# A change to a kernel

A Trainium2 kernel in raw Bass for eight cores. Each change is traced through the code before it is run; then its result is given, and at the end why.

## The inputs

From the reference program:

~~~python
D_MODEL = 2048
BATCH = 4
SEQ = 2048
DEPTH = 1
DEC_BATCH = 8
DEC_SEQ = 8
PAST_LEN = 16384
PAGE_SIZE = 128
N_HEADS_A = 8
HEAD_DIM = 128
D_ATTN = N_HEADS_A * HEAD_DIM
D_CONV = D_MODEL - D_ATTN
CONV_WIDTH = 31
DILATED_PATTERNS = ((128, 1), (512, 4), (2048, 16))
MAX_WINDOW = max(w for w, _ in DILATED_PATTERNS)
BAND_BLOCK = 128
D_FF = 4 * D_MODEL
D_IN = 3 * D_ATTN + 2 * D_CONV
LN_EPS = 1e-5
DN_ALPHA = (2 * DEPTH) ** 0.25
DN_BETA = (8 * DEPTH) ** -0.25
ATTN_SCALE = HEAD_DIM ** -0.5
kernel_name = 'hymba_dilated_attn_conformer_conv_decode_step'
def setup_inputs(seed: int = 0) -> dict:
    key = jax.random.key(seed)
    ks = jax.random.split(key, 18)
    n_buf = min(MAX_WINDOW, PAST_LEN)
    nrm = lambda k, shape, scale: jax.random.normal(k, shape, jnp.float32) * scale
    return {
        'x_prompt': nrm(ks[0], (BATCH, SEQ, D_MODEL), 1.0),
        'x_sample': nrm(ks[1], (DEC_BATCH, DEC_SEQ, D_MODEL), 1.0),
        'cache_k': nrm(ks[2], (DEPTH, DEC_BATCH, n_buf, N_HEADS_A, HEAD_DIM), 1.0),
        'cache_v': nrm(ks[3], (DEPTH, DEC_BATCH, n_buf, N_HEADS_A, HEAD_DIM), 1.0),
        'state_conv': nrm(ks[4], (DEPTH, DEC_BATCH, CONV_WIDTH - 1, D_CONV), 0.5),
        'w_in': nrm(ks[5], (DEPTH, D_MODEL, D_IN), D_MODEL ** -0.5),
        'w_dw': nrm(ks[6], (DEPTH, CONV_WIDTH, D_CONV), CONV_WIDTH ** -0.5),
        'b_dw': nrm(ks[7], (DEPTH, D_CONV), 0.02),
        'ln_conv_g': 1.0 + nrm(ks[8], (DEPTH, D_CONV), 0.02),
        'ln_conv_b': nrm(ks[9], (DEPTH, D_CONV), 0.02),
        'w_out': nrm(ks[10], (DEPTH, D_ATTN + D_CONV, D_MODEL), (D_ATTN + D_CONV) ** -0.5 * DN_BETA),
        'ln1_g': 1.0 + nrm(ks[11], (DEPTH, D_MODEL), 0.02),
        'ln1_b': nrm(ks[12], (DEPTH, D_MODEL), 0.02),
        'w_up': nrm(ks[13], (DEPTH, D_MODEL, D_FF), D_MODEL ** -0.5),
        'w_down': nrm(ks[14], (DEPTH, D_FF, D_MODEL), D_FF ** -0.5 * DN_BETA),
        'ln2_g': 1.0 + nrm(ks[15], (DEPTH, D_MODEL), 0.02),
        'ln2_b': nrm(ks[16], (DEPTH, D_MODEL), 0.02),
    }
~~~

## The kernel

This version passes the check below. Parts that the changes do not touch are left out, as marked.

~~~python
import numpy as np
import concourse.bass as bass
import concourse.mybir as mybir
from concourse.bass_utils import run_bass_kernel_spmd
F32 = mybir.dt.float32
BF16 = mybir.dt.bfloat16
AF = mybir.ActivationFunctionType
ALU = mybir.AluOpType
D = 2048
NP = 1024
NS = 8
NT = NP + NS
DIN = 5120
DFF = 8192
ALPHA = float(2.0 ** 0.25)
# ... lines 16 to 37 left out
    def up(self, name, *event, by=1):
        self.count[name] = self.count.get(name, 0) + by
        self.table[(name,) + event] = self.count[name]
        return self.sem(name), by
    def up16(self, name, *event):
        return self.up(name, *event, by=16)
    def at(self, name, *event):
        return 1 if self.known is None else self.known[(name,) + event]
# ... lines 46 to 48 left out
    def wait_ge(self, name, *event):
        value = self.marks.at(name, *event)
        if self.seen.get(name, 0) < value:
            self.seen[name] = value
            self.h.wait_ge(self.marks.sem(name), value)
def conv_order():
    order = [(0, j) for j in range(7)]
# ... lines 56 to 64 left out
def att_order():
# ... lines 66 to 69 left out
    steps, later, wo = [], [], 0
    for n in range(len(items) + 3):
# ... lines 72 to 96 left out
            wo += 1
        while later and later[0][0] <= n:
# ... lines 99 to 105 stand in the diff
PRODUCT = {"M2": ("X2", "B11"), "M4": ("A22", "TC"), "M1": ("X1", "TA"), "M5": ("X5", "B22"), "M3": ("A11", "TB"),
           "M7": ("X7", "TE"), "M6": ("X6", "TD")}
TEMPS = ("C21", "C22", "C11", "C12")
def weight_order():
    order = [("up0", 0, p) for p in range(4)] + [("U", 1, 0)] + [("D", 0, i) for i in range(4)]
    for b in range(1, 7):
# ... lines 112 to 114 left out
        order += [("D", b, i) for i in range(4)]
    return order + [("up7", 7, p) for p in range(4)] + [("dn7", 7, i) for i in range(4)]
# ... lines 117 to 122 stand in the diff
        ks = (2 * k2, 2 * k2 + 1)
        out += [("sub", t, k) for k in ks] + [("mul", t, k) for k in ks]
        out += [("hT", t, c) for k in ks for c in range(4 * k, 4 * k + 4)]
    return out
def back_order():
# ... lines 128 to 164 stand in the diff
            else:
                steps += [[("hsum", "TD"), ("hsum", "TE")], [("hsum", "TA")], [("hsum", "TC")], [], [],
# ... lines 167 to 171 left out
        kind, b, p = WORDER[s]
# ... lines 173 to 235 left out
    return steps
# ... lines 237 to 247 stand in the diff
            bank[s] = (2 * (u % 4), 2)
# ... lines 249 to 253 left out
def front_banks():
    order = [("gl", ch, ti, x) for ch in range(1, 8) for ti in range(3) for x in "ag"]
# ... lines 256 to 262 left out
    bank = {g: (6 + i) % 8 for i, g in enumerate(order)}
# ... lines 264 to 279 left out
def _build(nc, M):
    def din(name, shape):
# ... lines 282 to 288 stand in the diff
    woutP_d = din("woutP", [16, 128, 2048])
    wupP_d = din("wupP", [32, 128, 4096])
# ... lines 291 to 307 left out
    ks_d = dout("ks", [2040, 1024])
# ... lines 309 to 315 stand in the diff
    cur = [base]
    def region(nbytes):
        o = cur[0]
        cur[0] += (nbytes + 31) // 32 * 32
# ... lines 320 to 333 stand in the diff
        t = at(name, so[0], shape, dt)
        so[0] += (nbytes + 31) // 32 * 32
# ... lines 336 to 347 left out
    so[0] = SM + 7200
# ... lines 349 to 357 stand in the diff
    u_ext = at("u_ext", CV + 18784, [128, 8, 1092], BF16)
    cacc = at("cacc", CV, [128, 8, CE], F32)
# ... lines 360 to 364 left out
    KT = at("KT", KTO, [128, 8, 2048], BF16)
    VN = at("VN", VNO, [128, 16, 1024], BF16)
    vst = [at("vst%d" % i, SL + 16384 + i * 1024, [128, 256], F32) for i in range(4)]
# ... lines 368 to 375 stand in the diff
    EP = [at("EP%d" % i, TMP + i * 1024, [128, 512], BF16) for i in range(6)]
# ... lines 377 to 401 stand in the diff
    ATT = att_order()
# ... lines 403 to 405 left out
        if kind in ("S", "sS", "sO", "sT"):
            S_BANK[(kind, key[0])] = len(S_BANK) % 4
    N_OF = {tuple(s[2:]): s[1] for s in ATT if s[0] == "S"}
    def ps(bank, n, p=128):
        return banks[bank][:p, :n]
# ... lines 411 to 506 left out
    def sp_front(sp):
        sp.h.dma_start(out=pch, in_=pch_d).then_inc(*M.up16("pch", 0))
        sp.h.dma_start(out=lnT, in_=lnT_d).then_inc(*M.up16("lnT", 0))
        sp.wait_ge("u", 7, 2)
        sp.h.dma_start(out=convT_d, in_=u32).then_inc(*M.up16("convT", "last"))
# ... lines 512 to 521 left out
        for hp in range(4):
            for tt in range(8, 17):
# ... lines 524 to 531 left out
                if tt == 15:
                    sp.h.dma_start(out=vscr_v[:, :, hp * 256:hp * 256 + 256], in_=VN[:, :, hp * 256:hp * 256 + 256]) \
                        .then_inc(*M.up16("vscr%d" % hp, 0))
        for vi in range(4):
            M.up("vst%d" % vi, "last", by=0)
    def v16_load(sp, hp):
# ... lines 538 to 541 left out
            sp.wait_ge("att", "pv", N_OF[(2 * hp - 3, 1, 5)])
# ... lines 543 to 550 stand in the diff
        for kind, *key in ATT:
# ... lines 552 to 556 left out
    def pe_front(pe):
        held = {}
        def take(bank):
            if bank in held:
                pe.wait_ge(*held[bank])
        def group(out, pairs, event):
            n = len(pairs)
            for i, (l, r) in enumerate(pairs):
                mm = pe.h.matmul(out, l, r, start=(i == 0), stop=(i == n - 1))
            mm.then_inc(*M.up("pj", *event))
        for c in range(16):
            for j in range(2):
                pe.wait_ge("half%d%d" % (j, c // 8), 0)
                pe.wait_ge("xo%d" % (c // 2), 0)
                for ti, (t0, n) in enumerate(XT3):
                    mm = pe.h.matmul(ps(3 * j + ti, n), slots[:, j, c, :], xo[:, c, t0:t0 + n],
# ... lines 573 to 638 left out
        def take(bank):
            if bank in held:
                pe.wait_ge(*held[bank])
# ... lines 642 to 755 left out
        act.h.mul(out=lnA, in_=lnT[:, 0:2, :], mul=ALPHA).then_inc(*M.up("lnA", 0))
# ... lines 757 to 782 left out
        act.h.copy(out=u6c, in_=u_ext[:, 6, :]).then_inc(*M.up("u6c", 0))
# ... lines 784 to 800 left out
        order = [(q, ch) for q in range(3) for ch in range(8)]
# ... lines 802 to 812 left out
                        act.h.mul(out=S1[:, c0:c0 + cn], in_=ps(FB[("st", q, 0)], cn), mul=1.0 / 1024.0) \
# ... lines 814 to 943 left out
        for q, (t0, n) in enumerate(CT3):
# ... lines 945 to 952 left out
            dve.h.scalar_tensor_tensor(out=Q1[:, t0:t0 + n], in0=ps(FB[("st", q, 1)], n), scalar=1.0 / 1024.0,
                                       in1=csq[i % 2][:, :n], op0=ALU.mult, op1=ALU.subtract) \
                .then_inc(*M.up("cv", q))
        for q, (t0, n) in enumerate(CT3):
# ... lines 957 to 976 left out
    def dve_att(dve):
        for kind, *key in ATT:
# ... lines 979 to 1004 left out
            elif kind == "sO":
# ... lines 1006 to 1014 left out
                dve.h.tensor_scalar(out=ao_s[0:8, (h % 4) * 128:(h % 4 + 1) * 128], in0=o[0:8, 0:128],
# ... lines 1016 to 1022 stand in the diff
    def w_buf(s):
# ... lines 1024 to 1027 left out
        kind, b, p = WORDER[s]
# ... lines 1029 to 1033 left out
    COPY = {"M2": "C22", "M4": "C11", "M5": "C12"}
    FREED = {"M1": "g", "M3": "k3", "M7": "g7", "M6": "k6"}
    U_STEPS = [s for s, w in enumerate(WORDER) if w[0] == "U"]
    def xs(s):
        return U_STEPS.index(s) % 2
# ... lines 1039 to 1053 stand in the diff
        k = 4 * (4 * (b - 1) + p) + TEMPS.index(q) - 5
        if k < 0:
            return "hid", 0, 3, "C22"
# ... lines 1057 to 1069 stand in the diff
            if dc > 1:
                pool.wait_ge("lnQ", x, t, dc - 1)
            pool.h.tensor_tensor(out=Q[:, :n], in0=Q[:, :n], in1=g[:, :n], op=ALU.add) \
                .then_inc(*M.up("lnQ", x, t, dc))
        for kind, *key in BACK:
# ... lines 1075 to 1081 stand in the diff
                    square_sum("L", t, i, ln2[t % 2][1], tmp[SQ2.index((i, t)) % 2], TL[t][1])
            elif kind == "wp":
# ... lines 1084 to 1090 stand in the diff
                    pool.wait_ge(*w_done(N_RING - 5 if s < N_RING + 7 else N_RING - 1))
                stage, b, p = WORDER[s]
                src = (wupP_d if stage in ("up0", "U", "up7") else wdnP_d)[4 * b + p]
                pool.h.dma_start(out=buf, in_=src.rearrange("p (q n) -> p q n", q=4)).then_inc(*M.up16(name, "w", s))
            elif kind == "ws" and key[1] > 0:
                s, x = key
                r, name = w_buf(s)
# ... lines 1098 to 1104 stand in the diff
                        .then_inc(*M.up("wsP", s, 2))
                else:
# ... lines 1107 to 1109 left out
    def sp_back(sp):
        for kind, *key in BACK:
            if kind == "xr":
# ... lines 1113 to 1119 stand in the diff
                sp.wait_ge("bk", "Ux", 6, 3, "M6")
                for i in range(2):
                    sp.wait_ge("hsave%d" % i, 0)
                    sp.h.dma_start(out=(cB[0] if i == 0 else oA[1]).rearrange("p c n -> p (c n)"), in_=hscr_d[i]) \
                        .then_inc(*M.up16("hload%d" % i, 0))
            elif kind == "copy":
                i, b = key
                sp.wait_ge("bk", "dn", b, 3, 2)
# ... lines 1128 to 1138 left out
        sp.wait_ge("copy", "last")
        sp.wait_ge("yout", "last")
    def pe_back(pe, held):
        def take(bank, n=2):
            for b in range(bank, bank + n):
                if b in held:
                    pe.wait_ge(*held[b])
        def hold(bank, n, event):
            for b in range(bank, bank + n):
                held[b] = event
# ... lines 1149 to 1167 stand in the diff
            if w in ("X5", "X2"):
# ... lines 1169 to 1177 left out
        for step in BACK:
            kind, key = step[0], step[1:]
# ... lines 1180 to 1192 stand in the diff
                s, f2 = fc % 4, fc // 4
# ... lines 1194 to 1200 stand in the diff
                hold(b, nb, ("rl0",) + key)
            elif kind == "Ux":
                blk, p, x = key
# ... lines 1204 to 1210 stand in the diff
                wide(b, [(wt[:, c, :], H[h][:, c, :]) for c in range(8)], step)
                hold(b, nb, ("cp", blk, p, x) if x in COPY else ("ud", blk, p, FREED[x]))
            elif kind == "dn":
                blk, dc, t = key
                j, h2 = dc % 8, dc // 8
                s = WSTEP[("D", blk, j // 2)]
                b, nb = BB[step]
# ... lines 1218 to 1222 left out
                for p in range(4):
                    for q in ("C11", "C12", "C21", "C22"):
                        pe.wait_ge("hid", blk, p, q)
                    for f2 in range(2):
                        mm = pe.h.matmul(ps(b, n), w[:, (1, 0, 3, 2)[2 * h2 + f2], j % 2, p, :],
                                         hid[(4 * blk + p) % 5][:, f2, t0:t0 + n], start=(k == 0), stop=(k == 7))
                        k += 1
                mm.then_inc(*M.up("bk", *step))
                hold(b, 1, ("acc",) + step)
            elif kind == "up7":
                fc, t = key
                s, f2 = N_RING + fc % 4, fc // 4
                b, nb = BB[step]
                take(b, nb)
                pe.wait_ge(w_buf(s)[1], "w", s)
# ... lines 1238 to 1246 stand in the diff
                dc = DC7[i]
                s, u, h2 = N_RING + 4 + dc % 8 // 2, dc % 2, dc // 8
                b, nb = BB[step]
                take(b, nb)
# ... lines 1251 to 1259 stand in the diff
                t0, n = TL[t]
                if i == 0:
                    take(6, 1)
                pe.wait_ge("acc", "dn7", i, t)
                mm = pe.h.matmul(ps(6, n), ones2, acc[:, DC7[i], t0:t0 + n], start=(i == 0), stop=(i == 15))
                if i == 15:
                    mm.then_inc(*M.up("bk", "statL", t, 0))
                    hold(6, 1, ("mean", "statL", t))
            elif kind in ("stat", "statL"):
# ... lines 1269 to 1275 stand in the diff
                    b, nb = 6 if i == 0 else BB[step][0] if two_banks else 7, 2 if two_banks else 1
                    take(b, nb)
                    pe.wait_ge("ones2", 0)
                    pe.wait_ge(("lnS", "lnQ")[i], x, t, 15)
                    if two_banks:
                        wide(b, [(ones2, src)], (kind, t, i))
                    else:
                        pe.h.matmul(ps(b, n), ones2, src[:, :n], start=True, stop=True) \
                            .then_inc(*M.up("bk", kind, t, i))
                    hold(b, nb, ("mean" if i == 0 else "var", kind, t))
    def act_back(act):
        for step in BACK:
# ... lines 1288 to 1294 stand in the diff
                else:
# ... lines 1296 to 1310 stand in the diff
                act.wait_ge("lnv", kind, t)
                act.h.activation(out=Q[:, :n], in_=v[:, :n], func=AF.Exp, scale=-0.5).then_inc(*M.up("rs", kind, t))
# ... lines 1313 to 1337 stand in the diff
                g = temp_of(b, p, q)
                act.wait_ge("ud", b, p, {"C21": "a", "C12": "b", "C11": "g7", "C22": "k6"}[q])
                act.h.activation(out=g, in_=g, func=AF.Relu).then_inc(*M.up("rl", *key))
                act.wait_ge("rl", *key)
                if n >= 5:
                    act.wait_ge(*w_done(WSTEP[("D", (n - 5) // 4, 3)]))
                t0 = HALF * (q[2] == "2")
                act.h.activation(out=hid[n % 5][:, int(q[1] == "2"), t0:t0 + HALF], in_=g, func=AF.Square) \
                    .then_inc(*M.up("hid", *key))
# ... lines 1347 to 1356 stand in the diff
                i, t = key
                t0, n = TL[t]
                a, Q = acc[:, DC7[i], t0:t0 + n], ln2[t % 2][1]
                act.wait_ge("acc", *step)
                if i == 0:
                    if t >= 2:
                        act.wait_ge("nrm", "mulL", t - 2, 3)
                    act.h.activation(out=Q[:, :n], in_=a, func=AF.Square).then_inc(*M.up("sqr", "L", t, 0))
# ... lines 1365 to 1369 left out
            elif kind == "y":
# ... lines 1371 to 1373 left out
                act.wait_ge("nrm", "mulL", t, c // 4)
                act.h.activation(out=a, in_=a, func=AF.Identity, scale=lnT[:, 2, c:c + 1],
                                 bias=lnT[:, 3, c:c + 1]).then_inc(*M.up("y", t, c))
    def dve_back(dve):
        acc_last = {}
        def sum_add(x, t, dc, S, first, a, n):
# ... lines 1380 to 1416 stand in the diff
                    dve.wait_ge(*(("acc", "dn7", 15, t) if last else ("acc", "out", t, 15)))
                else:
                    dve.wait_ge("rs", "stat" + last, t)
                    dve.wait_ge("nrm", "sub" + last, t, k)
                dve.h.tensor_tensor(out=a, in0=a, in1=(S if kind[:3] == "sub" else Q)[:, :n].unsqueeze(1)
                                    .to_broadcast([128, 4, n]), op=ALU.subtract if kind[:3] == "sub" else ALU.mult) \
# ... lines 1423 to 1446 stand in the diff
                r, name = w_buf(s)
# ... lines 1448 to 1452 left out
            elif kind == "uc":
                b, p, x = key
                M1, M3, M7, M6 = (two(BB[("Ux", b, p, m)][0]) for m in FREED)
                C21, C22, C11, C12 = (temp_of(b, p, q) for q in TEMPS)
                if x == "a":
                    dve.wait_ge("cp", b, p, "M2")
                    dve.wait_ge("cp", b, p, "M4")
                    dve.wait_ge(*temp_before(b, p, "C21"))
                    ins = dve.h.tensor_tensor(out=C21, in0=C22, in1=C11, op=ALU.add)
                elif x == "g5":
                    dve.wait_ge("cp", b, p, "M5")
                    dve.wait_ge("ud", b, p, "g")
                    ins = dve.h.tensor_tensor(out=C11, in0=C11, in1=C12, op=ALU.subtract)
# ... lines 1466 to 1492 stand in the diff
                t0, n = T3[t]
# ... lines 1494 to 1500 stand in the diff
                elif blk == 1:
                    dve.wait_ge("acc", "dn", 0, dc, t)
                    dve.h.scalar_tensor_tensor(out=a, in0=p, scalar=lnA[:, 1, dc:dc + 1], in1=a, op0=ALU.add,
                                               op1=ALU.add).then_inc(*M.up("acc", *step))
                else:
                    dve.wait_ge("acc", "dn", blk - 1, dc, t)
                    dve.h.tensor_tensor(out=a, in0=p, in1=a, op=ALU.add).then_inc(*M.up("acc", *step))
# ... lines 1508 to 1518 stand in the diff
                    sum_add("L", t, i, ln2[t][0], (("L", t, 0), acc[:, 0, t0:t0 + n]), a, n)
# ... lines 1520 to 1538 left out
        sp = Engine(nc.sync, M)
# ... lines 1540 to 1547 left out
ORDER = np.concatenate([np.arange(512), NP + np.arange(4), 512 + np.arange(512), NP + 4 + np.arange(4)])
def _quadrants(w_up, w_down):
    up = w_up.reshape(2, 8, 128, 8, 2, 4, 128).transpose(3, 5, 2, 4, 0, 1, 6)
    up = np.stack([up[:, :, :, 0, 1], up[:, :, :, 0, 0], up[:, :, :, 1, 1], up[:, :, :, 1, 0]], axis=3)
# ... lines 1552 to 1591 left out
def kernel(x_prompt, x_sample, cache_k, cache_v, state_conv, w_in, w_dw, b_dw, ln_conv_g, ln_conv_b,
# ... lines 1593 to 1602 left out
    lnT = np.ascontiguousarray(np.stack([f(a)[0].reshape(16, 128).T for a in (ln1_g, ln1_b, ln2_g, ln2_b)], axis=1))
# ... lines 1604 to 1609 left out
    for c in range(8):
        b, half = c // 2, c % 2
# ... lines 1612 to 1618 stand in the diff
        in_maps.append(dict(
            xTP=xTP, xc=tile_x(ctx), xo=tile_x(np.concatenate([ctx[NP - 32:], xres], axis=0)),
# ... lines 1621 to 1633 left out
    cp = np.zeros((1, 4, 30, 1024), np.float32)
# ... lines 1635 to 1656 left out
~~~

## The check

Each version is built for the chip and then run in the instruction-level simulator with its race detector on. The run must end, and the outputs must be finite and agree with the reference within bounds. A version can fail by a data race, a semaphore race, a deadlock, NaN or inf, wrong values, a read of memory that it has not written, or a refusal by the build. The simulator fills memory that was never written with NaN and refuses most reads of bytes that still belong to an earlier tile. The race detector takes semaphore waits and drains, with what follows from them, as order. Queue order serves between TensorE's matmuls and transposes, except in the row-tile case below; on another engine it does not order a compute instruction's write after an earlier compute instruction's read, whatever the distance. It also counts as data races, when nothing orders them, two engines on one PSUM bank and 32-partition quadrant, reads included; two matmuls from different row tiles of one tiling mode into one bank and quadrant; and two Pool instructions in which different Q7 cores both read or both write the same 16 partitions, the cores being counted from each operand's start partition. A wait on an engine's compute instruction covers its earlier compute instructions. Most reads of SBUF or PSUM bytes last written under another tensor's name are refused, padding included.

## Change 1, to the kernel above

~~~diff
--- before.py
+++ after.py
@@ -99,7 +99,9 @@
             steps.append(later.pop(0)[1])
     return steps + [x[1] for x in later]
 HALF = 516
-TL = [(0, 516), (516, 264), (780, 144), (924, 108)]
+ROW = 520
+LT = [(0, 516), (516, 344), (860, 172)]
+TL = [(0, 392), (392, 344), (736, 184), (920, 112)]
 SILU_PIECES = [[(0, 354, 0, 0)], [(354, 512, 0, 354), (512, 708, 1, 0)],
                [(708, 1024, 1, 196), (1054, 1058, 0, 512), (1058, 1062, 1, 512)]]
 DC7 = [dc for i in range(4) for dc in (2 * i, 2 * i + 1, 2 * i + 8, 2 * i + 9)]
@@ -117,6 +119,12 @@
 WORDER = weight_order()
 WSTEP = {w: s for s, w in enumerate(WORDER)}
 N_RING = WSTEP[("up7", 7, 0)]
+def xr_order():
+    order = [(0, dc) for dc in range(16)]
+    for st in range(20):
+        order += [(t, dc) for t, dc in ((1, st), (2, st - 4)) if 0 <= dc < 16]
+    return order
+XRL = xr_order()
 def norm_order(t):
     out = []
     for k2 in range(2):
@@ -128,37 +136,42 @@
     steps, todo = [], []
     xr_next = [5]
     def xr_load():
-        if xr_next[0] < 32:
+        if xr_next[0] < len(XRL):
             steps.append(("xr", xr_next[0]))
             xr_next[0] += 1
     def drain(n):
         for _ in range(min(n, len(todo))):
             steps.append(todo.pop(0))
-    for t in range(2):
-        for dc in range(16):
-            steps.append(("out", t, dc))
-            xr_load()
-            if t == 1:
-                if dc in (1, 3, 5):
-                    steps.append(("wp", dc // 2))
-                if dc == 13:
-                    steps.append(("wp", 3))
-                if dc == 0:
-                    steps.append(("stat", 0))
-                    todo += norm_order(0)
-                else:
-                    drain(4)
-    drain(99)
+    for dc in range(16):
+        steps.append(("out", 0, dc))
+        xr_load()
+    for st in range(20):
+        for t, dc in ((1, st), (2, st - 4)):
+            if 0 <= dc < 16:
+                steps.append(("out", t, dc))
+                xr_load()
+                if t == 2 and dc in (1, 3, 5, 13):
+                    steps.append(("wp", (1, 3, 5, 13).index(dc)))
+        if st == 0:
+            steps.append(("stat", 0))
+            todo += norm_order(0)
+        elif st == 17:
+            drain(99)
+            steps.append(("stat", 1))
+            todo += norm_order(1)
+        else:
+            drain(2)
     steps.append(("hsave", 0))
     for t in range(2):
         for i in range(8):
             p, fc = i // 2, i // 2 + 4 * (i % 2)
             steps.append(("up0", fc, t))
             if t == 0:
-                if i == 0:
-                    steps.append(("stat", 1))
-                    todo += norm_order(1)
-                drain(6)
+                if i == 1:
+                    drain(99)
+                    steps.append(("stat", 2))
+                    todo += norm_order(2)
+                drain(4)
                 if i == 7:
                     drain(99)
                     steps.append(("hsave", 1))
@@ -237,11 +250,10 @@
 def back_banks(steps):
     bank, i, j, u = {}, 0, 0, 0
     for s in steps:
-        wide = s[0] in ("out", "up0") or (s[0] in ("up7", "dn7") and s[2] == 0)
-        if wide or s[0] == "stat" or s == ("statL", 0):
+        if s[0] == "up0" or s == ("stat", 0) or s[:2] == ("out", 0):
             bank[s] = (2 * (i % 3), 2)
             i += 1
-        elif s[0] in ("up7", "dn7"):
+        elif s[0] in ("out", "up7", "dn7"):
             bank[s] = (j % 6, 1)
             j += 1
         elif s[0] == "Ux":
@@ -282,7 +294,7 @@
         return nc.dram_tensor(name, list(shape), F32, kind="ExternalInput").ap()
     def dout(name, shape):
         return nc.dram_tensor(name, list(shape), F32, kind="ExternalOutput").ap()
-    xTP_d = din("xTP", [2, 16, 128, HALF])
+    xTP_d = din("xTP", [16, 128, NT])
     xo_d = din("xo", [128, 16, NX])
     xc_d = din("xc", [128, 16, NP])
     winP_d = din("winP", [40, 128, 2048])
@@ -309,7 +321,7 @@
     vs_d = dout("vs", [2048, 1024])
     convs_d = dout("convs", [22, 1024])
     vscr_d = nc.dram_tensor("vscr", [2048, 1024], BF16, kind="Internal").ap()
-    hscr_d = nc.dram_tensor("hscr", [2, 128, 8 * HALF], BF16, kind="Internal").ap()
+    hscr_d = nc.dram_tensor("hscr", [2, 128, 8 * ROW], BF16, kind="Internal").ap()
     vscr_v = vscr_d.rearrange("(j p) n -> p j n", p=128)
     vscr_g = vscr_d.rearrange("(m r) n -> m r n", r=16)
     base = (nc.sbuf_base + 31) // 32 * 32
@@ -320,14 +332,14 @@
         return o
     def at(name, off, shape, dt):
         return nc.alloc_sbuf_tensor_at(name, list(shape), dt, offset=off).ap()
-    XC = region(33024)
+    XC = region(33280)
     XO = region(34048)
     KTO = region(32768)
     VNO = region(32768)
     CV = region(36256)
     SL = region(24576)
     TMP = region(11392)
-    SM = region(8000)
+    SM = region(7744)
     assert cur[0] <= nc.sbuf_top, (cur[0], nc.sbuf_top)
     so = [SM]
     def small(name, shape, dt, nbytes):
@@ -349,9 +361,9 @@
     lnT = small("lnT_s", [128, 4, 16], F32, 256)
     lnA = small("lnA", [128, 2, 16], F32, 128)
     eps_c = small("eps_c", [128, 1], F32, 4)
-    assert so[0] <= SM + 8000, so[0] - SM
-    psum = nc.alloc_psum_tensor("psum", [128, 8, 512], F32).ap()
-    banks = [psum[:, i, :] for i in range(8)]
+    assert so[0] <= SM + 7744, so[0] - SM
+    psum = nc.alloc_psum_tensor("psum", [128, 8 * 512], F32).ap()
+    banks = [psum[:, i * 512:(i + 1) * 512] for i in range(8)]
     slots = at("slots", SL, [128, 6, 16, 128], BF16)
     xo = at("xo_s", XO, [128, 16, NX], BF16)
     xc = at("xc_s", XC, [128, 16, NP], BF16)
@@ -368,8 +380,8 @@
     u6c = at("u6c", SL + 20480, [128, 1092], BF16)
     masks = at("masks", SL + 16448, [128, 7, 512], BF16)
     QT = at("QT", XC, [128, 8, NT], BF16)
-    cB = [at("cB%d" % i, XC + 16512 + i * 8256, [128, 8, HALF], BF16) for i in range(2)]
-    kv_off = [XO + 16512, XO + 24768, CV + 25152, SL, SL + 8224]
+    cB = [at("cB%d" % i, XC + 16640 + i * 8320, [128, 8, ROW], BF16) for i in range(2)]
+    kv_off = [XO + 16640, XO + 24896, CV + 25152, SL, SL + 8224]
     kc = [at("kc%d" % i, o, [128, 2048], BF16) for i, o in enumerate(kv_off)]
     vc = [at("vc%d" % i, o + 4096, [128, 16, 129], BF16) for i, o in enumerate(kv_off)]
     v16 = [at("v16_%d" % i, CV + i * 8192, [128, 16, 256], BF16) for i in range(2)]
@@ -377,25 +389,25 @@
     R_ = at("R_", TMP + 6144, [128, 512], F32)
     qc = [at("qc%d" % i, TMP + 8192 + i * 1024, [128, 512], BF16) for i in range(2)]
     ao_s = at("ao_s", TMP + 10240, [8, 512], BF16)
-    oA = [at("oA%d" % i, XO + i * 8256, [128, 8, HALF], BF16) for i in range(2)]
+    oA = [at("oA%d" % i, XO + i * 8320, [128, 8, ROW], BF16) for i in range(2)]
     wo_off = [SL + i * 4096 for i in range(6)] + [CV + 8768 + i * 4096 for i in range(4)] \
-        + [XO + 16512 + (i // 2) * 8256 + (i % 2) * 4096 for i in range(4)] + [XC + i * 4096 for i in range(2)]
+        + [XO + 16640 + (i // 2) * 8320 + (i % 2) * 4096 for i in range(4)] + [XC + i * 4096 for i in range(2)]
     wo = [at("wo%d" % i, o, [128, 2048], BF16) for i, o in enumerate(wo_off)]
     xr = [at("xr%d" % i, CV + 25216 + i * 2080, [128, HALF], F32) for i in range(5)]
     acc = at("acc", KTO, [128, 16, NT], F32)
-    ones2 = at("ones2", XO + 32992, [128, 128], F32)
+    ones2 = at("ones2", XO + 33152, [128, 128], F32)
     tmp = [at("tmp%d" % i, TMP + i * 2080, [128, HALF], F32) for i in range(5)]
-    ln1 = [[at("ln1_%s%d" % (x, t), XC + 8192 + (2 * t + i) * 2080, [128, HALF], F32) for i, x in enumerate("SQ")]
+    ln1 = [[at("ln1_%s%d" % (x, t), XC + 8320 + (0, 4160, 6912)[t] + i * (2080, 1376, 704)[t], [128, LT[t][1]], F32)
+            for i, x in enumerate("SQ")] for t in range(3)]
+    ln2 = [[at("ln2_%s%d" % (x, t), SM + (2 * t + i) * 1568, [128, 392], F32) for i, x in enumerate("SQ")]
            for t in range(2)]
-    ln2 = [[at("ln2_%s%d" % (x, t), SM + t * 4160 + i * (2080, 1056)[t], [128, (HALF, 264)[t]], F32)
-            for i, x in enumerate("SQ")] for t in range(2)]
-    h_sum = {x: at("h_" + x, o, [128, 8, HALF], BF16) for x, o in (("TA", XC), ("TD", XC + 8256), ("TE", XO + 16512))}
+    h_sum = {x: at("h_" + x, o, [128, 8, ROW], BF16) for x, o in (("TA", XC), ("TD", XC + 8320), ("TE", XO + 16640))}
     H = {"B11": oA[0], "B12": oA[1], "TB": oA[1], "B21": cB[0], "TC": cB[0], "B22": cB[1], **h_sum}
     hid = [at("hid%d" % i, CV + 512 + i * 4128 if i < 4 else CV + 25216, [128, 2, NT], BF16) for i in range(5)]
     hid7 = [at("hid7_%d" % i, o, [128, 4, NT], BF16) for i, o in enumerate((CV + 8768, CV + 25216))]
     raw = [at("raw%d" % i, o, [128, 4, 1024], BF16)
-           for i, o in enumerate((CV + 17024, XO + 24768, SL + 8192, SL + 16384))]
-    last_w = [at("last_w%d" % i, o, [128, 4, 1024], BF16) for i, o in enumerate((XC, XC + 8256, XO + 16512, CV + 512))]
+           for i, o in enumerate((CV + 17024, XO + 24960, SL + 8192, SL + 16384))]
+    last_w = [at("last_w%d" % i, o, [128, 4, 1024], BF16) for i, o in enumerate((XC, XC + 8320, XO + 16640, CV + 512))]
     X52 = [at("X52_%d" % i, o, [128, 2, 1024], BF16) for i, o in enumerate((CV + 29344, SL))]
     X1 = [at("X1_%d" % i, o, [128, 1024], BF16) for i, o in enumerate((CV + 33440, SL + 4096))]
     FB = front_banks()
@@ -543,8 +555,10 @@
         sp.h.dma_start(out=v16[hp % 2], in_=vscr_g[:, :, hp * 256:hp * 256 + 256]).then_inc(*M.up16("v16_%d" % (hp % 2), hp))
     def xr_load(sp, k):
         if k >= 5:
-            sp.wait_ge("acc", "out", (k - 5) // 16, (k - 5) % 16)
-        sp.h.dma_start(out=xr[k % 5], in_=xTP_d[k // 16, k % 16]).then_inc(*M.up16("xr%d" % (k % 5), k))
+            sp.wait_ge("acc", "out", *XRL[k - 5])
+        t, dc = XRL[k]
+        t0, n = LT[t]
+        sp.h.dma_start(out=xr[k % 5][:, :n], in_=xTP_d[dc][:, t0:t0 + n]).then_inc(*M.up16("xr%d" % (k % 5), k))
     def sp_att(sp):
         v16_load(sp, 0)
         v16_load(sp, 1)
@@ -1016,7 +1030,7 @@
                                     scalar1=rc[h % 4][0:8, 0:1], scalar2=None, op0=ALU.mult).then_inc(*M.up("ao", h))
     BACK = back_order()
     BB = back_banks(BACK)
-    SQ1 = [(t, dc) for t in range(2) for dc in range(1, 16)]
+    SQ1 = [(t, dc) for t, dc in XRL if dc > 0]
     SQ2 = [s[1:] for s in BACK if s[0] == "dn7" and s[1] > 0]
     RL0 = [s[1:] for s in BACK if s[0] == "up0"]
     RL7 = [s[1:] for s in BACK if s[0] == "up7"]
@@ -1039,15 +1053,11 @@
     def x_before(s):
         k = U_STEPS.index(s)
         return U_STEPS[k - 2] if k >= 2 else None
-    def two(bank, n=HALF):
-        return psum[:, bank:bank + 2, 0:n // 2]
-    def as_two(ap):
-        return ap.rearrange("p (a n) -> p a n", a=2)
+    def two(bank):
+        return psum[:, bank * 512 + 256:bank * 512 + 256 + HALF]
     def out_of(step):
         b, nb = BB[step]
-        if nb == 2:
-            return two(b), as_two
-        return ps(b, TL[step[2]][1]), lambda ap: ap
+        return two(b) if nb == 2 else ps(b, (LT if step[0] == "out" else TL)[step[1] if step[0] == "out" else step[2]][1])
     def temp_of(b, p, q):
         return tmp[(4 * (4 * (b - 1) + p) + TEMPS.index(q)) % 5]
     def temp_before(b, p, q):
@@ -1057,13 +1067,12 @@
         return "hid", k // 16 + 1, k // 4 % 4, TEMPS[k % 4]
     def stats_of(kind, t):
         if kind == "stat":
-            return ln1[t][0], ln1[t][1], tmp[3 + t], HALF
+            return ln1[t][0], ln1[t][1], tmp[3 + t % 2], LT[t][1]
         return ln2[t % 2][0], ln2[t % 2][1], tmp[4], TL[t][1]
     def stat_out(kind, t, i):
-        n = stats_of(kind, t)[3]
-        if kind == "stat" or t == 0:
-            return two(6 if i == 0 else BB[(kind, t)][0]), as_two
-        return ps(6 + i, n), lambda ap: ap
+        if (kind, t) == ("stat", 0):
+            return two(6 if i == 0 else BB[(kind, t)][0])
+        return ps(6 + i, stats_of(kind, t)[3])
     def pool_back(pool):
         def square_sum(x, t, dc, Q, g, n):
             pool.wait_ge("sqr", x, t, dc)
@@ -1075,7 +1084,7 @@
             if kind == "out":
                 t, dc = key
                 if dc:
-                    square_sum("o", t, dc, ln1[t][1], tmp[SQ1.index((t, dc)) % 3], HALF)
+                    square_sum("o", t, dc, ln1[t][1], tmp[SQ1.index((t, dc)) % 3], LT[t][1])
             elif kind == "dn7":
                 i, t = key
                 if i:
@@ -1084,7 +1093,7 @@
                 s, = key
                 buf, name = w_buf(s)
                 if s < 4:
-                    pool.wait_ge("bk", "out", 1, (1, 3, 5, 13)[s])
+                    pool.wait_ge("bk", "out", 2, (1, 3, 5, 13)[s])
                 elif s < N_RING + 4:
                     pool.wait_ge(*w_done(s - 4))
                 else:
@@ -1098,7 +1107,7 @@
                 pool.wait_ge(name, "w", s)
                 if x == 2:
                     if x_before(s) is None:
-                        pool.wait_ge("acc", "out", 1, 15)
+                        pool.wait_ge("acc", "out", 2, 15)
                     else:
                         pool.wait_ge(*w_done(x_before(s)))
                     pool.h.tensor_tensor(out=X1[xs(s)], in0=r[:, 1, :], in1=r[:, 2, :], op=ALU.add) \
@@ -1113,7 +1122,8 @@
                 xr_load(sp, key[0])
             elif kind == "hsave":
                 i, = key
-                sp.wait_ge("hT", i, 15)
+                sp.wait_ge("hT", 2 * i, 15)
+                sp.wait_ge("pad", 0)
                 sp.h.dma_start(out=hscr_d[i], in_=(cB[0] if i == 0 else oA[1]).rearrange("p c n -> p (c n)")) \
                     .then_inc(*M.up16("hsave%d" % i, 0))
             elif kind == "hload":
@@ -1149,19 +1159,14 @@
         def wide(bank, terms, event):
             n = len(terms)
             for i, (w, x) in enumerate(terms):
-                for a in range(2):
-                    mm = pe.h.matmul(banks[bank + a][:, 0:HALF // 2], w, x[:, a * (HALF // 2):(a + 1) * (HALF // 2)],
-                                     start=(i == 0), stop=(i == n - 1))
+                pe.h.matmul(banks[bank][:, 256:512], w, x[:, 0:256], start=(i == 0), stop=(i == n - 1))
+                mm = pe.h.matmul(banks[bank + 1][:, 0:HALF - 256], w, x[:, 256:HALF], start=(i == 0), stop=(i == n - 1))
             mm.then_inc(*M.up("bk", *event))
-        def tile(step, terms, at_col):
-            b, nb = BB[step]
-            if nb == 2:
-                wide(b, terms, step)
-                return
-            t0, n = at_col
+        def narrow(out, terms):
+            n = len(terms)
             for i, (w, x) in enumerate(terms):
-                mm = pe.h.matmul(ps(b, n), w, x[:, t0:t0 + n], start=(i == 0), stop=(i == len(terms) - 1))
-            mm.then_inc(*M.up("bk", *step))
+                mm = pe.h.matmul(out, w, x, start=(i == 0), stop=(i == n - 1))
+            return mm
         def stationary(s, w):
             r, name = w_buf(s)
             pe.wait_ge(name, "w", s)
@@ -1180,13 +1185,19 @@
             if kind == "out":
                 t, dc = key
                 b, nb = BB[step]
-                take(b)
+                take(b, nb)
                 pe.wait_ge("wo%d" % WO_SLOT[dc], "wo", dc)
                 pe.wait_ge("oA", 7, 1)
                 pe.wait_ge("oAs", 7)
                 pe.wait_ge("silu", 2, 7)
                 w = wo[WO_SLOT[dc]].rearrange("p (c n) -> p c n", c=16)
-                wide(b, [(w[:, e, :], (oA if e < 8 else cB)[t][:, e % 8, :]) for e in range(16)], step)
+                f, n = t > 0, LT[t][1]
+                x0 = LT[t][0] - f * HALF
+                terms = [(w[:, e, :], (oA if e < 8 else cB)[f][:, e % 8, x0:x0 + n]) for e in range(16)]
+                if nb == 2:
+                    wide(b, terms, step)
+                else:
+                    narrow(ps(b, n), terms).then_inc(*M.up("bk", *step))
                 hold(b, nb, ("acc",) + step)
             elif kind == "up0":
                 fc, t = key
@@ -1194,7 +1205,7 @@
                 b, nb = BB[step]
                 take(b)
                 pe.wait_ge(w_buf(s)[1], "w", s)
-                pe.wait_ge("hT", t, 15)
+                pe.wait_ge("hT", 2 * t, 15)
                 w = w_buf(s)[0].rearrange("p q (c n) -> p q c n", c=8)
                 wide(b, [(w[:, (1, 0, 3, 2)[2 * f2 + c // 8], c % 8, :], (oA if c < 8 else cB)[t][:, c % 8, :])
                          for c in range(16)], step)
@@ -1204,7 +1215,7 @@
                 b, nb = BB[step]
                 w, h = PRODUCT[x]
                 wt = stationary(WSTEP[("U", blk, p)], w).rearrange("p (c n) -> p c n", c=8)
-                pe.wait_ge("hT", 1, 15)
+                pe.wait_ge("hT", 2, 15)
                 if h[0] == "T":
                     pe.wait_ge("hsum", h)
                 take(b)
@@ -1238,9 +1249,14 @@
                 for i in range(2):
                     pe.wait_ge("hload%d" % i, 0)
                 w = w_buf(s)[0].rearrange("p q (c n) -> p q c n", c=8)
-                f = TL[t][0] // HALF
-                tile(step, [(w[:, (1, 0, 3, 2)[2 * f2 + c // 8], c % 8, :], (oA if c < 8 else cB)[f][:, c % 8, :])
-                            for c in range(16)], (TL[t][0] % HALF, TL[t][1]))
+                n0, n = TL[t]
+                for f in range(2):
+                    x0, x1 = max(n0, f * HALF), min(n0 + n, (f + 1) * HALF)
+                    if x0 < x1:
+                        mm = narrow(banks[b][:, x0 - n0:x1 - n0],
+                                    [(w[:, (1, 0, 3, 2)[2 * f2 + c // 8], c % 8, :],
+                                      (oA if c < 8 else cB)[f][:, c % 8, x0 - f * HALF:x1 - f * HALF]) for c in range(16)])
+                mm.then_inc(*M.up("bk", *step))
                 hold(b, nb, ("rl7",) + key)
             elif kind == "dn7":
                 i, t = key
@@ -1251,9 +1267,9 @@
                 pe.wait_ge(w_buf(s)[1], "w", s)
                 pe.wait_ge("hid7", 7, t)
                 w = w_buf(s)[0].rearrange("p q (u c n) -> p q u c n", u=2, c=4)
-                n0 = TL[t][0]
-                tile(step, [(w[:, (1, 0, 3, 2)[2 * h2 + fc // 4], u, fc % 4, :], hid7[fc // 4][:, fc % 4, n0:n0 + TL[t][1]])
-                            for fc in range(8)], (0, TL[t][1]))
+                n0, n = TL[t]
+                narrow(ps(b, n), [(w[:, (1, 0, 3, 2)[2 * h2 + fc // 4], u, fc % 4, :], hid7[fc // 4][:, fc % 4, n0:n0 + n])
+                                  for fc in range(8)]).then_inc(*M.up("bk", *step))
                 hold(b, nb, ("acc",) + step)
             elif kind == "peS":
                 t, i = key
@@ -1269,7 +1285,7 @@
                 t = key[0]
                 S, Q, v, n = stats_of(kind, t)
                 x = "o" if kind == "stat" else "L"
-                two_banks = kind == "stat" or t == 0
+                two_banks = (kind, t) == ("stat", 0)
                 for i, src in enumerate((S, Q)):
                     if i == 0 and kind == "statL" and t >= 2:
                         continue
@@ -1288,7 +1304,8 @@
             kind, key = step[0], step[1:]
             if kind == "out":
                 t, dc = key
-                a = acc[:, dc, t * HALF:(t + 1) * HALF]
+                t0, n = LT[t]
+                a = acc[:, dc, t0:t0 + n]
                 act.wait_ge("acc", *step)
                 if dc == 0:
                     act.h.activation(out=ln1[t][1], in_=a, func=AF.Square).then_inc(*M.up("sqr", "o", t, 0))
@@ -1296,15 +1313,14 @@
                     i = SQ1.index((t, dc))
                     if i >= 3:
                         act.wait_ge("lnQ", "o", *SQ1[i - 3])
-                    act.h.activation(out=tmp[i % 3], in_=a, func=AF.Square).then_inc(*M.up("sqr", "o", t, dc))
+                    act.h.activation(out=tmp[i % 3][:, :n], in_=a, func=AF.Square).then_inc(*M.up("sqr", "o", t, dc))
             elif kind in ("stat", "statL"):
                 t = key[0]
                 S, Q, v, n = stats_of(kind, t)
-                p, view = stat_out(kind, t, 0)
                 act.wait_ge("bk", kind, t, 0)
                 if kind == "statL" and t >= 2:
                     act.wait_ge("nrm", "subL", t - 2, 3)
-                act.h.mul(out=view(S[:, :n]), in_=p, mul=1.0 / D).then_inc(*M.up("mean", kind, t))
+                act.h.mul(out=S[:, :n], in_=stat_out(kind, t, 0), mul=1.0 / D).then_inc(*M.up("mean", kind, t))
                 act.wait_ge("var", kind, t)
                 act.h.activation(out=v[:, :n], in_=v[:, :n], func=AF.Ln, bias=eps_c[:, 0:1]) \
                     .then_inc(*M.up("lnv", kind, t))
@@ -1313,25 +1329,27 @@
             elif kind == "hT":
                 t, c = key
                 act.wait_ge("nrm", "mul", t, c // 4)
-                act.h.activation(out=(oA if c < 8 else cB)[t][:, c % 8, :], in_=acc[:, c, t * HALF:(t + 1) * HALF],
-                                 func=AF.Identity, scale=lnT[:, 0, c:c + 1], bias=lnT[:, 1, c:c + 1]) \
+                t0, n = LT[t]
+                f = t > 0
+                act.h.activation(out=(oA if c < 8 else cB)[f][:, c % 8, t0 - f * HALF:t0 + n - f * HALF],
+                                 in_=acc[:, c, t0:t0 + n], func=AF.Identity, scale=lnT[:, 0, c:c + 1], bias=lnT[:, 1, c:c + 1]) \
                     .then_inc(*M.up("hT", t, c))
             elif kind == "up0":
                 fc, t = key
                 q = "C%d%d" % (fc // 4 + 1, t + 1)
                 g = tmp[RL0.index(key) % 3]
                 act.wait_ge("bk", *step)
-                act.wait_ge("lnQ", "o", 1, 15)
-                act.h.activation(out=as_two(g), in_=two(BB[step][0]), func=AF.Relu).then_inc(*M.up("rl0", *key))
+                act.wait_ge("lnQ", "o", 2, 15)
+                act.h.activation(out=g, in_=two(BB[step][0]), func=AF.Relu).then_inc(*M.up("rl0", *key))
                 act.wait_ge("rl0", *key)
-                act.wait_ge("acc", "out", 1, 15)
+                act.wait_ge("acc", "out", 2, 15)
                 act.h.activation(out=hid[fc % 4][:, fc // 4, t * HALF:(t + 1) * HALF], in_=g, func=AF.Square) \
                     .then_inc(*M.up("hid", 0, fc % 4, q))
             elif kind == "cp":
                 b, p, x = key
                 act.wait_ge("bk", "Ux", b, p, x)
                 act.wait_ge(*temp_before(b, p, COPY[x]))
-                act.h.copy(out=as_two(temp_of(b, p, COPY[x])), in_=two(BB[("Ux", b, p, x)][0])).then_inc(*M.up("cp", *key))
+                act.h.copy(out=temp_of(b, p, COPY[x]), in_=two(BB[("Ux", b, p, x)][0])).then_inc(*M.up("cp", *key))
             elif kind == "usq":
                 b, p, q = key
                 n = 4 * b + p
@@ -1347,10 +1365,9 @@
             elif kind == "up7":
                 fc, t = key
                 t0, n = TL[t]
-                p, view = out_of(step)
                 g = tmp[2 + RL7.index(key) % 2][:, :n]
                 act.wait_ge("bk", *step)
-                act.h.activation(out=view(g), in_=p, func=AF.Relu).then_inc(*M.up("rl7", *key))
+                act.h.activation(out=g, in_=out_of(step), func=AF.Relu).then_inc(*M.up("rl7", *key))
                 act.wait_ge("rl7", *key)
                 act.h.activation(out=hid7[fc // 4][:, fc % 4, t0:t0 + n], in_=g, func=AF.Square).then_inc(*M.up("hid7", *key))
             elif kind == "dn7":
@@ -1380,37 +1397,41 @@
             dve.wait_ge(*(("lnS", x, t, dc - 1) if dc > 1 else acc_last[first[0]]))
             dve.h.tensor_tensor(out=S[:, :n], in0=first[1] if dc == 1 else S[:, :n], in1=a, op=ALU.add) \
                 .then_inc(*M.up("lnS", x, t, dc))
+        def hv(x):
+            return H[x][:, :, 0:HALF]
         dve.wait_ge("pj", "q", 7, 2)
         dve.h.memset(ones2, 1.0).then_inc(*M.up("ones2", 0))
+        dve.h.memset(cB[0][:, :, HALF:ROW], 0.0)
+        dve.h.memset(oA[1][:, :, HALF:ROW], 0.0).then_inc(*M.up("pad", 0))
         for step in BACK:
             kind, key = step[0], step[1:]
             if kind == "out":
                 t, dc = key
-                k = 16 * t + dc
-                a = acc[:, dc, t * HALF:(t + 1) * HALF]
+                k = XRL.index((t, dc))
+                t0, n = LT[t]
+                a = acc[:, dc, t0:t0 + n]
                 dve.wait_ge("bk", *step)
                 dve.wait_ge("xr%d" % (k % 5), k)
-                dve.h.scalar_tensor_tensor(out=as_two(a), in0=as_two(xr[k % 5]), scalar=ALPHA, in1=two(BB[step][0]),
-                                           op0=ALU.mult, op1=ALU.add).then_inc(*M.up("acc", *step))
+                dve.h.scalar_tensor_tensor(out=a, in0=xr[k % 5][:, :n], scalar=ALPHA, in1=out_of(step), op0=ALU.mult,
+                                           op1=ALU.add).then_inc(*M.up("acc", *step))
                 acc_last[("o", t, dc)] = ("acc",) + step
                 if dc:
                     dve.wait_ge("acc", *step)
-                    sum_add("o", t, dc, ln1[t][0], (("o", t, 0), acc[:, 0, t * HALF:(t + 1) * HALF]), a, HALF)
+                    sum_add("o", t, dc, ln1[t][0], (("o", t, 0), acc[:, 0, t0:t0 + n]), a, n)
             elif kind in ("stat", "statL"):
                 t = key[0]
                 S, Q, v, n = stats_of(kind, t)
-                p, view = stat_out(kind, t, 1)
                 dve.wait_ge("mean", kind, t)
                 dve.h.tensor_tensor(out=v[:, :n], in0=S[:, :n], in1=S[:, :n], op=ALU.mult).then_inc(*M.up("ssq", kind, t))
                 dve.wait_ge("ssq", kind, t)
                 dve.wait_ge("bk", kind, t, 1)
-                dve.h.scalar_tensor_tensor(out=view(v[:, :n]), in0=p, scalar=1.0 / D, in1=view(v[:, :n]),
+                dve.h.scalar_tensor_tensor(out=v[:, :n], in0=stat_out(kind, t, 1), scalar=1.0 / D, in1=v[:, :n],
                                            op0=ALU.mult, op1=ALU.subtract).then_inc(*M.up("var", kind, t))
             elif kind in ("sub", "mul", "subL", "mulL"):
                 t, k = key
                 last = kind[3:]
                 S, Q, v, n = stats_of("stat" + last, t)
-                t0 = TL[t][0] if last else t * HALF
+                t0 = (TL if last else LT)[t][0]
                 a = acc[:, 4 * k:4 * k + 4, t0:t0 + n]
                 if kind[:3] == "sub":
                     dve.wait_ge("mean", "stat" + last, t)
@@ -1423,24 +1444,24 @@
                     .then_inc(*M.up("nrm", *step))
             elif kind == "hsum":
                 x, = key
-                dve.wait_ge("hT", 1, 15)
+                dve.wait_ge("hT", 2, 15)
                 if x in ("TD", "TE"):
                     a, b = ("B11", "B12") if x == "TD" else ("B21", "B22")
-                    dve.wait_ge("nrm", "mul", 1, 3)
-                    ins = dve.h.tensor_tensor(out=H[x], in0=H[a], in1=H[b], op=ALU.add)
+                    dve.wait_ge("nrm", "mul", 2, 3)
+                    ins = dve.h.tensor_tensor(out=hv(x), in0=hv(a), in1=hv(b), op=ALU.add)
                 elif x == "TA":
-                    dve.wait_ge("nrm", "mul", 1, 3)
-                    ins = dve.h.tensor_tensor(out=H[x], in0=H["B11"], in1=H["B22"], op=ALU.add)
+                    dve.wait_ge("nrm", "mul", 2, 3)
+                    ins = dve.h.tensor_tensor(out=hv(x), in0=hv("B11"), in1=hv("B22"), op=ALU.add)
                 elif x == "TC":
                     dve.wait_ge("bk", "up0", 7, 0)
                     dve.wait_ge("hsave0", 0)
                     dve.wait_ge("hsum", "TE")
-                    ins = dve.h.tensor_tensor(out=H[x], in0=H["B21"], in1=H["B11"], op=ALU.subtract)
+                    ins = dve.h.tensor_tensor(out=hv(x), in0=hv("B21"), in1=hv("B11"), op=ALU.subtract)
                 else:
                     dve.wait_ge("bk", "up0", 7, 1)
                     dve.wait_ge("hsave1", 0)
                     dve.wait_ge("hsum", "TD")
-                    ins = dve.h.tensor_tensor(out=H[x], in0=H["B12"], in1=H["B22"], op=ALU.subtract)
+                    ins = dve.h.tensor_tensor(out=hv(x), in0=hv("B12"), in1=hv("B22"), op=ALU.subtract)
                 ins.then_inc(*M.up("hsum", x))
             elif kind == "ws" and key[1] == 0:
                 s = key[0]
@@ -1466,27 +1487,27 @@
                 elif x == "k":
                     dve.wait_ge("bk", "Ux", b, p, "M1")
                     dve.wait_ge("ud", b, p, "a")
-                    ins = dve.h.tensor_tensor(out=as_two(C22), in0=M1, in1=as_two(C22), op=ALU.subtract)
+                    ins = dve.h.tensor_tensor(out=C22, in0=M1, in1=C22, op=ALU.subtract)
                 elif x == "g":
                     dve.wait_ge("bk", "Ux", b, p, "M1")
                     dve.wait_ge("ud", b, p, "a")
-                    ins = dve.h.tensor_tensor(out=as_two(C11), in0=M1, in1=as_two(C11), op=ALU.add)
+                    ins = dve.h.tensor_tensor(out=C11, in0=M1, in1=C11, op=ALU.add)
                 elif x == "b":
                     dve.wait_ge("bk", "Ux", b, p, "M3")
                     dve.wait_ge("ud", b, p, "g5")
-                    ins = dve.h.tensor_tensor(out=as_two(C12), in0=M3, in1=as_two(C12), op=ALU.add)
+                    ins = dve.h.tensor_tensor(out=C12, in0=M3, in1=C12, op=ALU.add)
                 elif x == "k3":
                     dve.wait_ge("bk", "Ux", b, p, "M3")
                     dve.wait_ge("ud", b, p, "k")
-                    ins = dve.h.tensor_tensor(out=as_two(C22), in0=as_two(C22), in1=M3, op=ALU.add)
+                    ins = dve.h.tensor_tensor(out=C22, in0=C22, in1=M3, op=ALU.add)
                 elif x == "g7":
                     dve.wait_ge("bk", "Ux", b, p, "M7")
                     dve.wait_ge("ud", b, p, "g5")
-                    ins = dve.h.tensor_tensor(out=as_two(C11), in0=as_two(C11), in1=M7, op=ALU.subtract)
+                    ins = dve.h.tensor_tensor(out=C11, in0=C11, in1=M7, op=ALU.subtract)
                 else:
                     dve.wait_ge("bk", "Ux", b, p, "M6")
                     dve.wait_ge("ud", b, p, "k3")
-                    ins = dve.h.tensor_tensor(out=as_two(C22), in0=as_two(C22), in1=M6, op=ALU.add)
+                    ins = dve.h.tensor_tensor(out=C22, in0=C22, in1=M6, op=ALU.add)
                 ins.then_inc(*M.up("ud", *key))
             elif kind == "dn":
                 blk, dc, t = key
@@ -1494,7 +1515,7 @@
                 a, p = acc[:, dc, t0:t0 + n], ps(BB[step][0], n)
                 dve.wait_ge("bk", *step)
                 if blk == 0:
-                    dve.wait_ge("hT", 1, 15)
+                    dve.wait_ge("hT", 2, 15)
                     dve.wait_ge("lnA", 0)
                     dve.h.scalar_tensor_tensor(out=a, in0=a, scalar=lnA[:, 0, dc:dc + 1], in1=p, op0=ALU.mult,
                                                op1=ALU.add).then_inc(*M.up("acc", *step))
@@ -1508,11 +1529,10 @@
             elif kind == "dn7":
                 i, t = key
                 t0, n = TL[t]
-                p, view = out_of(step)
                 a = acc[:, DC7[i], t0:t0 + n]
                 dve.wait_ge("bk", *step)
                 dve.wait_ge("acc", "dn", 6, DC7[i], 2)
-                dve.h.tensor_tensor(out=view(a), in0=p, in1=view(a), op=ALU.add).then_inc(*M.up("acc", *step))
+                dve.h.tensor_tensor(out=a, in0=out_of(step), in1=a, op=ALU.add).then_inc(*M.up("acc", *step))
                 acc_last[("L", t, i)] = ("acc",) + step
                 if t < 2 and i:
                     dve.wait_ge("acc", *step)
@@ -1612,7 +1632,7 @@
         own = x_prompt[b, half * NP:(half + 1) * NP]
         xs = x_sample[c]
         xres = np.concatenate([own, xs], axis=0)
-        xTP = np.ascontiguousarray(xres[ORDER].T.reshape(16, 128, 2, HALF).transpose(2, 0, 1, 3))
+        xTP = np.ascontiguousarray(xres[ORDER].T.reshape(16, 128, NT))
         ctx = x_prompt[b, 0:NP] if half == 1 else np.zeros((NP, D), np.float32)
         ck = cache_k[0, c].reshape(2048, 1024)
         cv = cache_v[0, c].reshape(2048, 1024)
~~~

### Trace

1. The hunks in order.
- Constants: `ROW = 520`, new `LT` (516, 344, 172), new `TL` (392, 344, 184, 112).
- `xr_order`/`XRL`: 48 residual loads instead of 32.
- `back_order`: out tiles 1 and 2 interleave, tile 2 four chunks behind; three `stat` steps.
- `back_banks`: only `up0`, `("stat", 0)` and `("out", 0, ..)` are two-bank.
- `xTP_d` and `hscr_d` change shape.
- XC +256 bytes, SM −256; the PSUM tensor becomes flat.
- cB, oA, kv_off, wo_off, ones2, ln1, ln2, h_sum, raw and last_w move.
- `xr_load`, SQ1, `two`, `out_of`, `stats_of`, `stat_out` are rewritten.
- Pool, SP, PE, ACT and DVE follow; new semaphore `pad` and two new memsets; host `xTP` layout.

2. Space. XC grows 33024→33280 and SM shrinks 8000→7744, so the total is unchanged. From `so[0] = SM + 7200`, lnT 256, lnA 128 and eps 32 end at 7616, under the assert at 7744. ln2 holds four blocks of 1568, ending at 6272; the old layout ended at 4160 + 2·1056 = 6272 too. cB[1] ends at 16640 + 16640 = 33280, exactly XC.

3. ln1. Tile 0 is at 8320..12480. Tile 1 is at 12480, 2·1376 bytes, to 15232 = 8320 + 6912. Tile 2 takes 2·704, to 16640, where cB[0] begins. TD covers 8320..16640: its DVE write waits `hT 2 15` and `nrm mul 2 3`. Those follow ACT's Q, and PE's stat reads through `var`. Closed.

4. XO. oA takes 0..16640. kv0 is 16640..24864 and kv1 24896..33120; ones2 starts at 33152 and ends at 33664, below 34048. raw[1] is 24960..33152, touching ones2 but not entering it. TE ends at 24960. Are the wo slots still matched to kv? wo[10] and wo[11] take 16640..24832, inside kv0. wo[12] takes 24960..29056, while kc[1] ends at 28992, so it now reaches 64 bytes into vc[1]; before, it matched kc[1] exactly. If the load waited only for kc[1]'s last score matmul this would be a race. The lines that wait before the wo loads are left out, so this stays open. A wait on the whole sample head covers it. wo[2] at SL+8192 already straddles kv3's last 32 bytes and kv4, so the loads cannot all rely on one exact kc match.

5. Padded rows. `hsave` sends whole rows of 520. Who writes columns 516..519? `memset(cB[0][:, :, HALF:ROW])` and the one on oA[1], the latter incrementing `pad`; a wait on it covers the earlier memset. SP waits `pad`. Do the memsets hit live xc or xo bytes? They stand after `pj q 7 2` and, in the DVE program, after attention work that waits on later PE results. oA and cB writers and matmul readers use columns 0..515, disjoint bytes. `wide` reads 0:256 and 256:516; `hv` trims h_sum, whose pads nobody reads. `hload` refills whole rows after `bk Ux 6 3 M6`.

6. PSUM span. `two(b)` is columns b·512+256 for 516: 256 in bank b, 260 in bank b+1. `wide` writes `banks[bank][:, 256:512]` and `banks[bank + 1][:, 0:260]`. These match, and no matmul crosses a bank. The Trainium skill lets VectorE and ScalarE read several banks in one instruction. Moving widths reach at most 392, under 512.

7. up7 straddle. For t=1, n0=392: f=0 gives x 392..516 to bank columns 0..124; f=1 gives 516..736 to columns 124..344. t=0 skips f=1, since max(0, 516) > 392; t=2 and t=3 skip f=0. Does the second group's start destroy the first? The Trainium skill's PSUM page says the start clears written bits over the bank, not data, and group one is finished by then. Its values survive. The last `mm` increments, after earlier matmuls. Closed.

8. xr ring. XRL: k=0..15 tile 0; k=16..19 (1,0..3); k=20 (1,4), k=21 (2,0); k=42 (1,15), k=43 (2,11), k=47 (2,15). `back_order` uses the same order, emitting 43 loads after the first five. Load k waits for `acc out XRL[k-5]`, the DVE reader of slot k%5. At k=21, slot 1 waits XRL[16]=(1,0). Widths n agree on both sides. The later reuse by X1 waits `acc out 2 15`, the last reader. The lines of X52's DVE writer are left out.

9. In-place normalisation. hT(1) writes oA[1]/cB[1] columns 0..343 while out(2, ·) still reads 344..515 (860−516=344). Disjoint. out(1,15) precedes stat 1 on PE, and hT(1) descends from it. hT(0) writes half 0, whose readers, out(0, ·), end before stat 0.

10. Step order. stat 0 follows out(1,0); its 24 items drain two at a time over st 1..12. At st 17 stat 1 follows out(1,15) from st 15; four items drain by st 19 and four at up0 i=0. At i=1 the rest drains, then stat 2 runs; 4·7 covers its 24 by i=7. PE at stat 1 needs `lnQ o 1 15`; Pool's last `wp` waits `bk out 2 13`, issued earlier on PE. No cycle appears.

11. Banks. stat 0 takes i=16, so banks 2 and 3; out(1,2) at j=2 takes bank 2 and waits held `var stat 0`, which DVE issues before its own out(1,2). stat 1 uses bank 6 then 7, both held by `mean stat 0`. `take(b, nb)` and `hold(b, nb)` agree. `statL 0` drops to banks 6 and 7, both kept in `held`.

12. Scratch. stat 2 reuses tmp[3]; DVE waited `rs stat 0` in mul(0), after ACT's last read. SQ1 rotates tmp[0..2] with `lnQ SQ1[i-3]`, and Pool consumes in the same order. up0 waits `lnQ o 2 15` before overwriting them.

13. wp and waits. Tile 2 trails tile 1, so `bk out 2 dc` frees wo slots up to dc for all tiles. `hsave 1` and up0 half 1 wait `hT 2 15`, which covers hT(1) earlier on ACT. `acc`, `lnS`, `sqr`, `lnQ`, `hT` and `pad` each have one incrementing engine.

14. Host. `reshape(16, 128, NT)` equals `xTP_d[dc]` sliced by t0, in the ORDER columns that acc uses. The y output lines are left out; the printed parts use TL.

15. No certain fault was found. The riskiest new access is the padded-row save, closed by `sp.wait_ge("pad", 0)`. The open item is wo[12]'s 64 bytes over vc[1], whose wait is not printed; a data race there is the main alternative. The forecast is a pass.

Verdict before the run: it passes the check (chance of passing: 77 in 100).

### Result

The version passed the check. It also gave the right result on a Trainium2 chip.

## Why change 1 passed

A near version read memory that it had not written, or went out of bounds:

~~~text
RuntimeError: Attempt to read data for sbuf tensor cB0_86 (id: 49) accessed memory that's potentially conflicting with
  - xc_s_63 (line 334, 
~~~

From that version to this one:

~~~diff
--- before.py
+++ after.py
@@ -1124,4 +1124,5 @@
                 i, = key
                 sp.wait_ge("hT", 2 * i, 15)
+                sp.wait_ge("pad", 0)
                 sp.h.dma_start(out=hscr_d[i], in_=(cB[0] if i == 0 else oA[1]).rearrange("p c n -> p (c n)")) \
                     .then_inc(*M.up16("hsave%d" % i, 0))
@@ -1401,4 +1402,6 @@
         dve.wait_ge("pj", "q", 7, 2)
         dve.h.memset(ones2, 1.0).then_inc(*M.up("ones2", 0))
+        dve.h.memset(cB[0][:, :, HALF:ROW], 0.0)
+        dve.h.memset(oA[1][:, :, HALF:ROW], 0.0).then_inc(*M.up("pad", 0))
         for step in BACK:
             kind, key = step[0], step[1:]
~~~

The weakest place is the whole-row save. With `ROW = 520`, `cB[0]` and `oA[1]` are `[128, 8, ROW]`, but ACT's hT activations and the earlier attention and SiLU outputs fill only columns 0 to 515 (`HALF = 516`). The save, `in_=(cB[0] if i == 0 else oA[1]).rearrange("p c n -> p (c n)")`, reads all 520 columns, so four columns of each of the eight rows need a writer under that name.

The two lines `dve.h.memset(cB[0][:, :, HALF:ROW], 0.0)` and `dve.h.memset(oA[1][:, :, HALF:ROW], 0.0).then_inc(*M.up("pad", 0))` supply it, and `sp.wait_ge("pad", 0)` orders the save behind both: by the check's rule, a wait on an engine's compute instruction covers its earlier compute instructions.

The near version lacks exactly these three lines. Its message names a read of tensor `cB0_86` that meets bytes of `xc_s_63`, the context tile that occupied XC before. That fits the save of `cB[0]`; the instruction is not named, but the added lines only write the padding and order the save behind that write, and no other printed read reaches those columns. The deciding rule is the check's own: most reads of SBUF or PSUM bytes last written under another tensor's name are refused, padding included.

Elsewhere the padding is not read: matmuls and `hv` stop at column 516.

The trace in hindsight. Step 5 decided it: it asked who writes columns 516 to 519 and closed on the memsets and the `pad` wait, which is what the near version lacks. Step 4's counts hold: "wo[12] takes 24960..29056, while kc[1] ends at 28992, so it now reaches 64 bytes into vc[1]; before, it matched kc[1] exactly". The list entry at 24960 is `wo_off[12]`, and kc[1] does run from 24896 to 28992, so the 64 bytes are right; before, both began at 24768, also right. So is "kv3's last 32 bytes and kv4" for wo[2]: kv3 ends at SL + 4096 + 4128 = SL+8224, 32 bytes past SL+8192. Step 1 is false in one word: it says that "only" `up0`, `("stat", 0)` and `("out", 0, ..)` are two-bank, but `back_banks` also gives each `Ux` product two banks, by `bank[s] = (2 * (u % 4), 2)`; nothing later rests on that. Step 4's wait is left out; the pass settles it for the simulator. Step 8 also left open X52's DVE writer, whose lines are not printed.

To carry over. When rows gain padding and a transfer moves whole rows, check that something writes the padding under that tensor's own name, and that the transfer waits for that write.
